# A change to a kernel

A Trainium2 kernel in raw Bass. Each change is traced through the code before it is run; then its result is given, and at the end why.

## The inputs

From the reference program:

~~~python
D_MODEL = 1024
BATCH = 1
SEQ = 512
DEPTH = 1
N_META = 16
D_MIX = D_MODEL
D_SC = D_MIX // 2
D_CF = D_MIX - D_SC
N_GROUPS_SC = 8
N_GROUPS_CF = 8
SC_WIDTH = 3
CF_WIDTH = 31
D_IN = 3 * D_SC + 2 * D_CF
PEER_HEADS = 8
PEER_N_KEYS = 128
PEER_N_EXPERTS = PEER_N_KEYS * PEER_N_KEYS
PEER_D_KEY = 256
PEER_D_HALF = PEER_D_KEY // 2
PEER_TOPK = 16
PEER_CHUNK = 256
EPS = 1e-6
FFN_HIDDEN = 2816
FFN_RESIDUAL_WEIGHT = 0.5
MLA_HEADS = 8
MLA_NOPE_DIM = 64
MLA_ROPE_DIM = 32
MLA_V_DIM = 64
Q_LORA_RANK = 192
KV_LORA_RANK = 128
ROPE_THETA = 10000.0
MAX_POS_OFFSET = 1024
FOX_HEADS = 8
FOX_HEAD_DIM = 64
FOX_WIDTH = FOX_HEADS * FOX_HEAD_DIM
FOX_BF_MIN = 1.0
FOX_BF_MAX = 6.0
MLA_WIDTH = MLA_HEADS * MLA_V_DIM
Q_BLOCK = 128
RMS_EPS = 1e-6
IN_SPLIT_SIZES = (Q_LORA_RANK, KV_LORA_RANK, MLA_ROPE_DIM,
                  FOX_WIDTH, FOX_WIDTH, FOX_WIDTH, FOX_HEADS,
                  D_MODEL, D_MODEL)
IN_WIDTH = sum(IN_SPLIT_SIZES)
_drawn_inputs = setup_inputs
def setup_inputs(seed=0):
    out = dict(first_inputs(seed))
    for name, value in second_inputs(seed + 1).items():
        if name != "x":
            out[name + "_2"] = value
    return out
def setup_inputs(seed=0):
    import zlib
    import numpy as np
    out = dict(_drawn_inputs(seed))
    spreads = {}
    factors = {'cf_ln_b': 2.936,
     'out_norm_g_sc': 3.05,
     'out_norm_g_cf': 2.974,
     'norm_ffn_g': 2.762,
     'ffn1_norm_2': 6.613,
     'mix_norm_2': 8.0,
     'mla_q_lat_norm_2': 8.0,
     'mla_kv_lat_norm_2': 8.0,
     'mla_q_nope_gain_2': 8.0,
     'mla_q_rope_gain_2': 8.0,
     'mla_k_nope_gain_2': 8.0,
     'mla_k_rope_gain_2': 8.0,
     'fox_q_gain_2': 8.0,
     'fox_k_gain_2': 8.0,
     'b_gate_2': 38.303,
     'ffn2_norm_2': 19.834}
    for name, (base, spread) in spreads.items():
        noise = np.random.default_rng([zlib.crc32(name.encode()), seed]).standard_normal(out[name].shape)
        drawn = base * np.exp(spread * noise) if base else spread * noise
        out[name] = __import__('jax').numpy.asarray(drawn.astype(out[name].dtype))
    for name, factor in factors.items():
        out[name] = (out[name] * factor).astype(out[name].dtype)
    return out
~~~

## The kernel

This version passes the check below. Parts that the changes do not touch are left out, as marked.

~~~python
from contextlib import ExitStack
import numpy as np
import concourse.bass as bass
from concourse import mybir
P = 128
F = mybir.dt.float32
U = mybir.dt.uint32
I32 = mybir.dt.int32
R = mybir.dt.float32r
BF = mybir.dt.bfloat16
ALU = mybir.AluOpType
ACT = mybir.ActivationFunctionType
X = mybir.AxisListType.X
EPS = 1e-6
D = 1024
NT = 4
# ... lines 17 to 34 left out
class Engine:
    def __init__(self, sem):
        self.sem, self.n, self.queue, self.seen = sem, 0, [], {}
    def wait(self, *tokens):
        for sem, value in tokens:
            if self.seen.get(id(sem), 0) < value:
                self.seen[id(sem)] = value
                self.queue.append(("wait", sem, value))
    def do(self, fn, *tokens, inc=True):
        self.wait(*tokens)
        self.queue.append(("do", fn, inc))
        if inc:
            self.n += 1
        return (self.sem, self.n)
    def now(self):
        return (self.sem, self.n)
# ... lines 51 to 73 left out
class Slots:
    def __init__(self, bufs):
        self.bufs, self.free, self.at = bufs, [[] for _ in bufs], 0
    def take(self):
        i = next(j % len(self.bufs) for j in range(self.at, self.at + len(self.bufs))
                 if self.free[j % len(self.bufs)] is not None)
        self.at = (i + 1) % len(self.bufs)
        free, self.free[i] = self.free[i], None
        return i, self.bufs[i], free
def program(nc, x, meta, wts, u, v, rows, cols, pos, ident, tri, mask, out, dump=None):
    with ExitStack() as ctx:
# ... lines 85 to 88 left out
        PE, DV, AC, PL, SP = (Engine(sem(n)) for n in ("pe", "dve", "act", "pool", "sp"))
        banks = Slots([ctx.enter_context(nc.psum_tensor(f"bank{i}", [P, 512], F)) for i in range(8)])
# ... lines 91 to 98 left out
        idb = sb("idb", [P, P], BF)
        maskb = sb("maskb", [P, P], BF)
# ... lines 101 to 106 left out
        RAW = NA - 3 * 2048
        LOW = RAW - 2 * 4096
        names = [0]
        def row(name):
            a, n = ROWS[name]
            return rowt[:, a:a + n]
        def col(name, i, rows_=P):
            a, n = COLS[name]
            return colt[0:rows_, a + i:a + i + 1]
        def ar(off, n, dt=F):
            assert off + n <= NA
            names[0] += 1
            return nc.alloc_sbuf_tensor_at(f"a{names[0]}", [P, n], dt, offset=base + 4 * off)[:]
# ... lines 120 to 122 left out
        hbufs = Slots([ar(LOW + 4096 * i, 4096, R).rearrange("p (s n) -> p s n", s=2) for i in range(2)])
# ... lines 124 to 151 left out
        def prefetch():
            while nextw[0] < len(order) and wbufs.free[wbufs.at] is not None:
# ... lines 154 to 156 left out
                loaded[key] = (i, buf, SP.dma(buf[:, 0:n], wts[c, :, 0:n], wsem[i], *free), n)
                nextw[0] += 1
        def weights(name, i):
            prefetch()
            return loaded[(name, i)][0:3]
        def drop(name, i, *tokens):
            slot = loaded.pop((name, i))[0]
            wbufs.free[slot] = list(tokens)
            prefetch()
        halves = {}
        def ahead():
            prefetch()
            while not paused[0] and hbufs.free[hbufs.at] is not None:
                key = next((k for k, _ in order if k in loaded and k[0] not in WHOLE), None)
                if key is None:
                    return
                i, buf, tw, n = loaded[key]
                hi_, hb, free = hbufs.take()
                ta = act(hb[:, 0, 0:n], buf[:, 0:n], ACT.Copy, tw, *free)
                tb = tt(hb[:, 1, 0:n], buf[:, 0:n], hb[:, 0, 0:n].bitcast(F), ALU.subtract, ta, tw, *free, eng=PL)
                halves[key] = (hi_, hb, tb)
                drop(key[0], key[1], tb)
        paused = [False]
        def weights2(name, i):
            ahead()
            return halves[(name, i)]
        def drop2(name, i, tok):
            slot = halves.pop((name, i))[0]
            hbufs.free[slot] = [tok]
            ahead()
# ... lines 187 to 201 left out
        def mm(o, a, b, start, stop, *tokens, inc=False):
            return PE.do(lambda e: e.matmul(o, a, b, start=start, stop=stop), *tokens, inc=inc)
        def tr(o, a, n, *tokens, inc=False):
            return PE.do(lambda e: e.transpose(o, a, idt[0:n, 0:n]), *tokens, inc=inc)
        def mm3(o, a, b, start, stop, *tokens, inc=False):
            mm(o, a[0], b[0], start, False, *tokens)
            mm(o, a[0], b[1], False, False)
            return mm(o, a[1], b[0], False, stop, inc=inc)
        def split(dst, sl, src, *tokens):
            hi_, lo_ = sl(dst[:, 0]), sl(dst[:, 1])
            ta = act(hi_, src, ACT.Copy, *tokens)
            return ta, tt(lo_, src, hi_.bitcast(F), ALU.subtract, ta, *tokens)
        def act(o, i, f, *tokens, **kw):
            return AC.do(lambda e: e.activation(o, i, f, **kw), *tokens)
        def tt(o, a, b, op, *tokens, eng=None):
            return (eng or DV).do(lambda e: e.tensor_tensor(o, a, b, op), *tokens)
        def ts(o, a, s1, s2, op0, op1, *tokens):
            if op1 is None:
                return DV.do(lambda e: e.tensor_scalar(o, a, s1, None, op0), *tokens)
            return DV.do(lambda e: e.tensor_scalar(o, a, s1, s2, op0, op1), *tokens)
        def stt(o, a, s, b, op0, op1, *tokens):
            return DV.do(lambda e: e.scalar_tensor_tensor(out=o, in0=a, scalar=s, in1=b, op0=op0, op1=op1), *tokens)
        def red(o, a, op, *tokens):
            return DV.do(lambda e: e.tensor_reduce(o, a, X, op), *tokens)
        def cp(o, a, *tokens, eng=None):
            return (eng or DV).do(lambda e: e.tensor_copy(o, a), *tokens)
        def acp(o, a, *tokens):
            return act(o, a, ACT.Copy, *tokens)
        csem, xsem = [sem("cs"), 0], [sem("xs"), 0]
        psem = [[sem(f"xs{i}"), 0] for i in range(NT)]
        h0 = ar(17952, 1024)
        t_m = SP.dma(h0[0:16, :], meta, xsem)
        t_x = [SP.dma(resid[:, t, :], x[t * P:(t + 1) * P, :], psem[t]) for t in range(NT)]
        for dst, src in ((idt, ident[0]), (onest, ident[1]), (ones1, ident[2]), (trit, tri), (maskf, mask),
                         (colt, cols), (rowt, rows), (postt, pos)):
            t_c = SP.dma(dst[:], src, csem)
        t_k = DV.do(lambda e: e.memset(mh[:], -0.5))
        t_ib = cp(idb[:], idt[:], t_c)
        t_mb = cp(maskb[:], maskf[:])
        prefetch()
        smat = [0]
        def small(n):
            a = smat[0]
            smat[0] += n
            assert smat[0] <= 1400
            return smalls[:, a:a + n]
# ... lines 248 to 251 left out
        def transpose_tile(src, n, gname, dst, off, ready, free, tmps=None):
# ... lines 253 to 300 left out
        def halves_of(buf, k, kt, sl):
            w = buf.rearrange("p s (k n) -> p s k n", k=k)
            return w[:, 0, kt, sl], w[:, 1, kt, sl]
# ... lines 304 to 336 left out
        for ct in range(4):
            A = proj_pair(("cf", ct), 0, t_xt)
            B = proj_pair(("cf", ct), 1, t_xt)
# ... lines 340 to 352 left out
        for ct in range(4):
            A = proj_pair(("sc", ct), 0, t_xt)
            B = proj_pair(("sc", ct), 1, t_xt)
# ... lines 356 to 382 left out
        def colsum(tiles, sq, ready):
            b, bank, bfree = banks.take()
            for ct in range(4):
                if sq:
                    ready[ct] = act(wide[ct], tiles[ct], ACT.Square, ready[ct], PE.now())
                src = wide[ct] if sq else tiles[ct]
# ... lines 389 to 395 left out
        b, bank, t = colsum([ysc[:, c, :] for c in range(4)], True, list(t_sc))
# ... lines 397 to 401 left out
        b, bank, t = colsum([acc[:, c, :] for c in range(4)], False, list(t_cf))
        for ct in range(4):
            t_cf[ct] = tt(acc[:, ct, :], acc[:, ct, :], bank[:], ALU.subtract, t)
        banks.free[b] = [t_cf[3]]
        b, bank, t = colsum([acc[:, c, :] for c in range(4)], True, list(t_cf))
# ... lines 407 to 410 left out
        b, bank, t = colsum([acc[:, c, :] for c in range(4)], True, list(t_cf))
# ... lines 412 to 415 left out
        def token_product(name, chunks, LT, ready, evac, width=512):
            bk = [banks.take() for _ in range(NT)]
            done = [None] * NT
            total = sum(n for _, n in chunks)
            kt0 = 0
            for c, nk in chunks:
                slot, buf, tw = weights2(name, c)
                for t in range(NT):
                    for k in range(nk):
                        kt = kt0 + k
# ... lines 426 to 435 left out
        def ev_h2(h, t, bank, tok):
            tk = tt(resid[:, t, h * 512:(h + 1) * 512], bank[:], resid[:, t, h * 512:(h + 1) * 512], ALU.add, tok)
# ... lines 438 to 442 left out
        def norm_tile(t, ready, scratch, sfree, dst, rowname):
            s, q, r = small(1), small(1), small(1)
            t1 = act(scratch, resid[:, t, :], ACT.Square, *ready, *sfree, AC.now(), accum_out=s)
            t2 = rsqrt_small(r, s, D, q, t1)
# ... lines 447 to 455 left out
        ready = []
# ... lines 457 to 465 left out
        def scores(h):
            slot, buf, tw = weights("wq", h)
            wv = buf[:].rearrange("p (k n) -> p k n", k=8)
            q = QT[h % 2]
            tq = []
            for s in range(2):
                b, bank, bfree = banks.take()
                for kt in range(8):
                    t = mm(bank[:], wv[:, kt, s * P:(s + 1) * P], HT[:, kt, :], kt == 0, kt == 7, tw, *t_hn, *bfree,
                           inc=(kt == 7))
# ... lines 476 to 479 left out
            for s in range(2):
                b, bank, bfree = banks.take()
# ... lines 482 to 544 left out
        def take_u(n, k):
            r = n % NR
            i, buf, free = ubufs.take()
            tok = PL.gather(buf, u, idx[:, r, k:k + 1], usem[i], *free, routed[n][0], *endq)
# ... lines 549 to 552 left out
        def weigh(n, td):
# ... lines 554 to 559 left out
            t2 = ts(g1[:, 4, :], a, 0.5, sm[:, r, 2:3], ALU.mult, ALU.mult, routed[n][1])
            t2 = tt(g1[:, 3, :], g1[:, 4, :], gat[:, r, :], ALU.mult, t2)
# ... lines 562 to 565 left out
        def take_v(n, k, t_w, bks):
            r = n % NR
            i, buf, free = vbufs.take()
            tok = PL.gather(buf, v, idx[:, r, k:k + 1], vsem[i], *free, *endq)
            di, db, dfree = diag.take()
            ta = act(db, idt[:], ACT.Copy, t_w, *dfree, *endq, scale=wgt[:, r, k:k + 1])
            for h in range(2):
                tp = mm(bks[h][1][:], db, buf[:, h * 512:(h + 1) * 512], n % 8 + k == 0, n % 8 == 7 and k == 15,
# ... lines 574 to 578 left out
        paused[0] = True
# ... lines 580 to 583 left out
        for n in range(-1, N):
# ... lines 585 to 590 left out
            for k in range(16):
# ... lines 592 to 595 left out
                if n >= 0:
                    tp = take_v(n, k, tw_, bks)
# ... lines 598 to 610 left out
        paused[0] = False
        for i in range(2):
            hbufs.free[i] = [PE.now(), DV.now()]
        FT = ar(0, 8192, R).rearrange("p (s k t) -> p s k t", s=2, k=8)
        FTl = lambda kt: (FT[:, 0, kt, :], FT[:, 1, kt, :])
        def norm_all(gname, ready, phase, off):
            got = []
# ... lines 618 to 620 left out
            for t in range(NT):
# ... lines 622 to 624 left out
                t2 = rsqrt_small(r, s, D, q, t1)
# ... lines 626 to 629 left out
        def ffn(f, d, gname, ready, evac, last):
            phase = [PE.now(), DV.now(), AC.now()]
# ... lines 632 to 636 left out
            for part in range(2):
                nf = 12 - 2 * part
                t_h = []
                for c in range(nf):
                    key = 12 * part + c
                    slot, buf, tw = weights2(f, key)
                    bk = []
                    for g in range(2):
                        b, bank, bfree = banks.take()
                        for kt in range(8):
                            t = mm3(bank[:], halves_of(buf, 8, kt, slice(g * P, (g + 1) * P)), FTl(kt), kt == 0, kt == 7,
                                    tw, *tx, *bfree, inc=(kt == 7))
                        bk.append((b, bank, t))
                    drop2(f, key, t)
                    si, sg, sfree = sgs.take()
                    hi_, ht, hfree = hts.take()
                    ta = act(sg, bk[0][1][:], ACT.Silu, bk[0][2], *sfree, *phase)
                    banks.free[bk[0][0]] = [ta]
                    tv = tt(ht, sg, bk[1][1][:], ALU.mult, ta, bk[1][2], *hfree, *phase)
                    banks.free[bk[1][0]] = [tv]
                    sgs.free[si] = [tv]
                    ta, tb = split(H, lambda x: x[:, c, :], ht, tv, *read)
                    hts.free[hi_] = [ta, tb]
                    t_h.append(tb)
                for h in range(2):
                    token_product(d, [(h * 6 + part * 3 + i, min(4, nf - 4 * i)) for i in range(3)],
                                  lambda kt: (H[:, 0, kt, :], H[:, 1, kt, :]), lambda kt: [t_h[kt]],
                                  lambda t, bank, tok: evac(h, t, bank, tok, part == 1))
                read = [PE.now()]
        t_res = [[], [], [], []]
        def ev_res(h, t, bank, tok, last):
            r = resid[:, t, h * 512:(h + 1) * 512]
            tk = stt(r, bank[:], 0.5, r, ALU.mult, ALU.add, tok, *t_res[t])
            t_res[t].append(tk)
            return tk
        ffn("f1", "d1", "g_f1", [[t] for t in t_x2t], ev_res, None)
        if dump == 'x3': return fin([y for x in t_res for y in x])
        phase = [PE.now(), DV.now(), AC.now()]
        tx = norm_all("g_m2", t_res, phase, 17920)
        p1 = [PE.now(), DV.now(), AC.now()]
        LAT = ar(16384, 4 * 360).rearrange("p (t n) -> p t n", t=4)
        TMP = ar(26176, 1024)
        TM2 = ar(27200, 640)
        SIG = ar(8192, 8192).rearrange("p (g t) -> p g t", g=16)
        t_lat = [None] * 4
        def ev_lat(t, bank, tok):
            t_lat[t] = act(LAT[:, t, :], bank[:, 0:360], ACT.Copy, tok, *phase)
            return t_lat[t]
        token_product("lat", [(0, 4), (1, 4)], FTl, tx, ev_lat, width=360)
        LF = small(32).rearrange("p (t h) -> p t h", t=4)
        LA = small(32).rearrange("p (t h) -> p t h", t=4)
        LB = small(32).rearrange("p (t h) -> p t h", t=4)
        CC = small(32).rearrange("p (t h) -> p t h", t=4)
        t1 = tt(LF, LAT[:, :, 352:360], row("bf").unsqueeze(1).to_broadcast([P, 4, 8]), ALU.add, *t_lat)
        t2 = act(LA, LF, ACT.Abs, t1)
        t3 = act(LB, LA, ACT.Exp, t2, scale=-1.0)
        t3 = act(LB, LB, ACT.Ln, t3, bias=1.0)
        t1 = ts(LF, LF, 0.0, None, ALU.min, None, t2)
        t_lf = tt(LF, LF, LB, ALU.subtract, t1, t3)
        b, bank, bfree = banks.take()
        for t in range(NT):
            for j in range(t + 1):
                tok = mm(bank[:, t * 8:t * 8 + 8], (trit if j == t else ones1)[:], LF[:, j, :], j == 0, j == t,
                         t_lf, *bfree, inc=(j == t))
        t_cc = cp(CC, bank[:, 0:32].rearrange("p (t h) -> p t h", t=4), tok)
        banks.free[b] = [t_cc]
        PF = small(4)
        ANG = small(64).rearrange("p (t n) -> p t n", t=4)
        KI = small(64).rearrange("p (t n) -> p t n", t=4)
        RR = small(64).rearrange("p (t n) -> p t n", t=4)
        COS = small(64).rearrange("p (t n) -> p t n", t=4)
        SIN = small(64).rearrange("p (t n) -> p t n", t=4)
        t1 = cp(PF, postt[:], t_c)
        t1 = tt(ANG, PF.unsqueeze(2).to_broadcast([P, 4, 16]), row("inv").unsqueeze(1).to_broadcast([P, 4, 16]),
                ALU.mult, t1)
        MAGIC = 12582912.0
        C1, C2, C3 = 6.28125, 1.9352436065673828e-03, -1.6364641e-07 - 0.0
        two_pi = 6.283185307179586
        C2 = float(np.float32(round((two_pi - C1) * 2 ** 22) / 2 ** 22))
        C3 = float(np.float32(two_pi - C1 - C2))
        t_rope = []
        for dst, shift in ((COS, 0.25), (SIN, 0.0)):
            t2 = ts(KI, ANG, 1.0 / two_pi, shift, ALU.mult, ALU.add, t1)
            t2 = ts(KI, KI, MAGIC, None, ALU.add, None, t2)
            t2 = ts(KI, KI, MAGIC, None, ALU.subtract, None, t2)
            t2 = stt(RR, KI, -C1, ANG, ALU.mult, ALU.add, t2)
            t2 = stt(RR, KI, -C2, RR, ALU.mult, ALU.add, t2)
            t2 = stt(RR, KI, -C3, RR, ALU.mult, ALU.add, t2)
            if shift:
                t2 = ts(RR, RR, two_pi / 4, None, ALU.add, None, t2)
            t2 = ts(RR, RR, 3.1415925, -3.1415925, ALU.min, ALU.max, t2)
            t1 = act(dst, RR, ACT.Sin, t2)
            t_rope.append(t1)
        FQ = ar(22016, 4 * 8 * 66).rearrange("p (t h n) -> p t h n", t=4, h=8)
        QTt = ar(17920, 4096)
        VV = [ar(24128, 2048).rearrange("p (t n) -> p t n", t=4)]
        KT = ar(0, 4096)
        sqb = [TMP[:, 0:512], TMP[:, 512:1024]]
        def head_norm(dst, src, gname, n, scale, tmp, ready, free):
            t1 = act(tmp, src, ACT.Square, *ready, *free, *sq_read, AC.now())
            ss, q, r = small8(), small8(), small8()
            k = src.shape[1]
            t1 = red(ss[:, 0:k], tmp, ALU.add, t1)
            sq_read[:] = [t1]
            t2 = rsqrt_small(r[:, 0:k], ss[:, 0:k], n, q[:, 0:k], t1)
            if scale != 1.0:
                t2 = ts(r[:, 0:k], r[:, 0:k], scale, None, ALU.mult, None, t2)
            t2 = tt(dst, src, r[:, 0:k].unsqueeze(2).to_broadcast([P, k, n]), ALU.mult, t2)
            return tt(dst, dst, row(gname).unsqueeze(1).to_broadcast([P, k, n]), ALU.mult, t2)
        nsm = 12
        sq_read = []
        sm8s = [small(8) for _ in range(nsm)]
        smn = [0]
        def small8():
            smn[0] += 1
            return sm8s[smn[0] % nsm]
        def heads_T(dst, src, n, ready, tiles=range(NT), *free):
            got = []
            for t in tiles:
                for q in range(2):
                    b, bank, bfree = banks.take()
                    for j in range(4):
                        tok = tr(bank[0:n, j * P:(j + 1) * P], src(t)[:, 4 * q + j, :], P, *ready, *bfree,
                                 inc=(j == 3))
                    tok = acp(dst[0:n, 4 * q:4 * q + 4, t * P:(t + 1) * P],
                              bank[0:n, :].rearrange("p (j t) -> p j t", j=4), tok, *free)
                    banks.free[b] = [tok]
                    got.append(tok)
            return got
        t_f = {}
        def ev_fq(which):
            def ev(t, bank, tok):
                if which == "fv":
                    tk = act(VV[0][:, t, :], bank[:], ACT.Copy, tok, *phase)
                    t_f.setdefault(which, []).append(tk)
# ... lines 772 to 782 stand in the diff
                t_f.setdefault(which, []).extend([tk, ta])
                return tk
            return ev
        fqfree = []
        token_product("fqkv", [(0, 4), (1, 4)], FTl, tx, ev_fq("fq"))
        QFT = QTt.rearrange("p (h t) -> p h t", h=8)
        t_qft = heads_T(QFT, lambda t: FQ[:, t], 66, t_f["fq"], range(NT), *p1)
# ... lines 790 to 865 stand in the diff
            a3 = act(TMP[:, 320:352], LAT[:, t, 320:352], ACT.Square, accum_out=qs[:, 8 + t:9 + t])
        qi_, qr_ = small(12), small(12)
        for k, n in ((0, 192), (4, 128), (8, 32)):
            t1 = ts(qi_[:, k:k + 4], qs[:, k:k + 4], 1.0 / n, EPS, ALU.mult, ALU.add, a3)
# ... lines 870 to 889 stand in the diff
            a, b_, c_, d_ = (tmps[:, i * k * 16:(i + 1) * k * 16].rearrange("p (h n) -> p h n", h=k) for i in range(4))
            x1, x2 = src[:, :, 0:16], src[:, :, 16:32]
            t1 = tt(a, x1, c, ALU.mult, *ready, *t_rope)
            t1 = tt(b_, x2, s, ALU.mult)
            t1 = tt(c_, x2, c, ALU.mult)
# ... lines 895 to 972 stand in the diff
        mxfree = [[], []]
        mtmp = [TMP[:, 0:512], TMP[:, 512:1024]]
        t_mt = []
        for hf in range(2):
            A, B = weights2("br", 2 * hf), weights2("br", 2 * hf + 1)
            for j in range(4):
                n = 4 * hf + j
                got = []
                for (slot, buf, tw), yt, rdy in ((A, YMT2, t_yl), (B, YFT2, t_yf2)):
                    b, bank, bfree = banks.take()
                    for kt in range(4):
                        tok = mm3(bank[:], halves_of(buf, 4, kt, slice(j * P, (j + 1) * P)),
                                  (yt[:, 0, kt, :], yt[:, 1, kt, :]), kt == 0, kt == 3, tw, *rdy, *bfree, inc=(kt == 3))
                    got.append((b, bank, tok))
                m = mtmp[n % 2]
                mx_ = MX[:, n % 2, :]
                t1 = tt(m, SIG[:, n, :], got[0][1][:], ALU.mult, got[0][2], t_sig, *p4)
                t2 = tt(mx_, SIG[:, 8 + n, :], got[1][1][:], ALU.mult, got[1][2], *t_yf2, *mxfree[n % 2])
                banks.free[got[0][0]] = [t1]
                banks.free[got[1][0]] = [t2]
                t2 = tt(mx_, mx_, m, ALU.add, t2, t1)
                ta = act(MT[0][:, n, :], mx_, ACT.Copy, t2, *p4)
                tb = tt(MT[1][:, n, :], mx_, MT[0][:, n, :].bitcast(F), ALU.subtract, ta)
                mxfree[n % 2] = [ta, tb]
                t_mt.append(tb)
            drop2("br", 2 * hf, tok)
            drop2("br", 2 * hf + 1, tok)
        t_res4 = [[], [], [], []]
        def ev_wo(h, t, bank, tok):
            r = resid[:, t, h * 512:(h + 1) * 512]
            tk = tt(r, bank[:], r, ALU.add, tok)
            t_res4[t].append(tk)
            return tk
        for h in range(2):
            token_product("wo", [(2 * h, 4), (2 * h + 1, 4)], lambda kt: (MT[0][:, kt, :], MT[1][:, kt, :]), t_mt,
# ... lines 1008 to 1010 left out
        def ev_out(h, t, bank, tok, last):
            r = resid[:, t, h * 512:(h + 1) * 512]
            tk = stt(r, bank[:], 0.5, r, ALU.mult, ALU.add, tok, *t_res[t])
            t_res[t].append(tk)
            if last:
                SP.dma(out[t * P:(t + 1) * P, h * 512:(h + 1) * 512], r, osem, tk)
            return tk
        ffn("f2", "d2", "g_f2", t_res4, ev_out, None)
        finish()
def arrange(i):
    a = {k: np.asarray(v) for k, v in i.items()}
    n = NCHUNK
    w = np.zeros((n, P, 2048), np.float32)
    def put(name, k, block):
        kt = -(-block.shape[0] // P)
        dst = w[CHUNKS[name][0] + k]
        for j in range(kt):
# ... lines 1028 to 1030 left out
    for c in range(4):
        s = slice(c * P, (c + 1) * P)
        put("cf", c, np.concatenate([wi[:, 1536:2048][:, s], wi[:, 2048:2560][:, s]], 1))
        put("sc", c, np.concatenate([wi[:, 0:512][:, s], wi[:, 1024:1536][:, s]], 1))
    for c in range(2):
        put("bg", c, wi[:, 512 + 256 * c:768 + 256 * c])
# ... lines 1037 to 1044 left out
    put("keys", 0, np.transpose(a["peer_sub_keys"][0], (3, 0, 1, 2)).reshape(P, 2048))
    for f, d, s in (("f1", "d1", "ffn1"), ("f2", "d2", "ffn2")):
        for c in range(22):
            put(f, c, np.concatenate([a[s + w_][0][:, c * P:(c + 1) * P] for w_ in ("_w_gate_2", "_w_up_2")], 1))
        token_major(d, a[s + "_w_down_2"][0])
    w2 = a["w_in_2"][0]
    lat = np.concatenate([w2[:, 0:352], w2[:, 1888:1896]], 1)
# ... lines 1052 to 1054 left out
    for c in range(8):
        put("gate", c, w2[:, 1896 + 256 * c:2152 + 256 * c])
    put("qb", 0, a["mla_w_qb_2"][0])
    put("kvb", 0, a["mla_w_kvb_2"][0])
    for hf in range(2):
        put("br", 2 * hf, a["w_branch_mla_2"][0][:, hf * 512:(hf + 1) * 512])
        put("br", 2 * hf + 1, a["w_branch_fox_2"][0][:, hf * 512:(hf + 1) * 512])
    token_major("wo", a["w_o_2"][0])
    rows = np.zeros((P, NROW), np.float32)
    half = 16
    inv = (np.float32(10000.0) ** (-np.arange(half, dtype=np.float32) / np.float32(half))).astype(np.float32)
    for name, v in (("g_ffn", a["norm_ffn_g"][0]), ("g_fin", a["final_norm_g"]), ("qn", a["mla_q_nope_gain_2"][0]),
                    ("qr", a["mla_q_rope_gain_2"][0]), ("kn", a["mla_k_nope_gain_2"][0]),
                    ("kr", a["mla_k_rope_gain_2"][0]), ("fq", a["fox_q_gain_2"][0]), ("fk", a["fox_k_gain_2"][0]),
                    ("bf", a["fox_b_f_2"][0]), ("inv", inv), ("iota", np.arange(16, dtype=np.float32))):
        at, m = ROWS[name]
        rows[:, at:at + m] = v[None, :]
    cols = np.zeros((P, NCOL), np.float32)
    def putc(name, v):
        at, m = COLS[name]
        cols[:, at:at + m] = v
    for name, v in (("g_mix", a["norm_mix_g"][0]), ("cf_b", a["cf_conv_b"][0]), ("ln_g", a["cf_ln_g"][0]),
                    ("ln_b", a["cf_ln_b"][0]), ("g_sc", a["out_norm_g_sc"][0]), ("g_cf", a["out_norm_g_cf"][0]),
                    ("g_f1", a["ffn1_norm_2"][0]), ("g_m2", a["mix_norm_2"][0]), ("g_f2", a["ffn2_norm_2"][0]),
                    ("g_kv", a["mla_kv_lat_norm_2"][0]), ("bg", a["b_gate_2"][0].reshape(-1))):
        putc(name, v.reshape(-1, P).T)
    for name, v in (("sc", a["sc_conv_w"][0]), ("cf", a["cf_conv_w"][0])):
        k = v.shape[0]
        putc(name, v.T.reshape(4, P, k).transpose(1, 0, 2).reshape(P, 4 * k))
    ql = a["mla_q_lat_norm_2"][0]
    at = COLS["g_ql"][0]
    cols[:, at] = ql[0:P]
    cols[0:64, at + 1] = ql[P:192]
    eye = np.eye(P, dtype=np.float32)
    k = np.arange(P)
    return {
        "x": np.ascontiguousarray(a["x"][0]), "meta": np.ascontiguousarray(a["meta_tokens"]), "wts": w,
        "u": np.ascontiguousarray(a["peer_u"][0]), "v": np.ascontiguousarray(a["peer_v"][0]), "rows": rows, "cols": cols,
# ... lines 1093 to 1099 stand in the diff
    from concourse.bass_utils import run_bass_kernel_spmd as _run
    nc = _bacc.Bacc("TRN2", target_bir_lowering=False, num_devices=1)
    arrays, args = {}, {}
    for name, a in arrange(inputs).items():
        arrays[f"in_{name}"] = a
        args[name] = nc.dram_tensor(f"in_{name}", a.shape, mybir.dt.from_np(a.dtype), kind="ExternalInput").ap()
    out = nc.dram_tensor("out_0", (512, 1024), F, kind="ExternalOutput").ap()
    program(nc, out=out, **args)
    r = _run(nc, [arrays], core_ids=[0])
    return r.results[0]["out_0"].reshape(1, 512, 1024)
~~~

## The check

Each version is built for the chip and then run in the instruction-level simulator with its race detector on. The run must end, and the outputs must be finite and agree with the reference within bounds. A version can fail by a data race, a semaphore race, a deadlock, NaN or inf, wrong values, a read of memory that it has not written, or a refusal by the build. The simulator fills memory that was never written with NaN and refuses most reads of bytes that still belong to an earlier tile.

## Change 1, to the kernel above

~~~diff
--- before.py
+++ after.py
@@ -772,11 +772,11 @@
                     return tk
                 src = bank[:].rearrange("p (h n) -> p h n", h=8)
                 d = FQ[:, t, :, :]
-                tk = head_norm(d[:, :, 0:64], src, which, 64, 0.125 if which == "fq" else 1.0,
+                tk = head_norm(d[:, :, 0:64], src, which, 64, -0.125 if which == "fq" else 1.0,
                                sqb[t % 2].rearrange("p (h n) -> p h n", h=8), [tok], phase + fqfree)
                 if which == "fq":
-                    ta = cp(d[:, :, 64:65], CC[:, t, :].unsqueeze(2), t_cc)
-                    ta = DV.do(lambda e: e.memset(d[:, :, 65:66], 1.0))
+                    ta = ts(d[:, :, 64:65], CC[:, t, :].unsqueeze(2), -1.0, None, ALU.mult, None, t_cc)
+                    ta = DV.do(lambda e: e.memset(d[:, :, 65:66], -1.0))
                 else:
                     ta = ts(d[:, :, 65:66], CC[:, t, :].unsqueeze(2), -1.0, None, ALU.mult, None, t_cc)
                     ta = DV.do(lambda e: e.memset(d[:, :, 64:65], 1.0))
@@ -790,76 +790,7 @@
         fqfree.extend([PE.now()])
         token_product("fqkv", [(2, 4), (3, 4)], FTl, tx, ev_fq("fk"))
         token_product("fqkv", [(4, 4), (5, 4)], FTl, tx, ev_fq("fv"))
-        for c in range(8):
-            slot, buf, tw = weights2("gate", c)
-            for j in range(2):
-                gi = 2 * c + j
-                b, bank, bfree = banks.take()
-                for kt in range(8):
-                    t = mm3(bank[:], halves_of(buf, 8, kt, slice(j * P, (j + 1) * P)), FTl(kt), kt == 0, kt == 7,
-                            tw, *bfree, inc=(kt == 7))
-                t_sig = act(SIG[:, gi, :], bank[:], ACT.Sigmoid, t, *phase, bias=col("bg", gi))
-                banks.free[b] = [t_sig]
-            drop2("gate", c, t)
-        KFT = KT.rearrange("p (h t) -> p h t", h=8)
-        t_kft = heads_T(KFT, lambda t: FQ[:, t], 66, t_f["fk"], range(NT), PE.now())
-        YM = ar(22016, 2048).rearrange("p (t n) -> p t n", t=4)
-        PB = Slots([ar(5632 + 512 * i, 512) for i in range(2)])
-        PTB = Slots([ar(6656 + 512 * i, 512) for i in range(2)])
-        mx = [small(8) for _ in range(2)]
-        nm = [small(8) for _ in range(2)]
-        ls = [small(8) for _ in range(2)]
-        li = [small(8) for _ in range(2)]
-        t_lse = [[], []]
-        def attention(QTv, KTv, n, V, ready, first):
-            got = []
-            for i in range(NT):
-                w = (i + 1) * P
-                ob, obank, ofree = banks.take()
-                a = i % 2
-                t_prev = list(t_lse[a])
-                for h in range(8):
-                    b, bank, bfree = banks.take()
-                    mm(bank[:, 0:w], QTv[0:n, h, i * P:w], KTv[0:n, h, 0:w], True, False, *ready, *bfree)
-                    t = mm(bank[:, i * P:w], idb[:], maskb[:], False, True, t_ib, t_mb, inc=True)
-                    t1 = red(mx[a][:, h:h + 1], bank[:, 0:w], ALU.max, t, *t_prev)
-                    t1 = ts(nm[a][:, h:h + 1], mx[a][:, h:h + 1], -1.0, None, ALU.mult, None, t1)
-                    pi, pb, pfree = PB.take()
-                    t2 = act(pb[:, 0:w], bank[:, 0:w], ACT.Exp, t1, *pfree, *first, bias=nm[a][:, h:h + 1],
-                             accum_out=ls[a][:, h:h + 1])
-                    banks.free[b] = [t2]
-                    b2, bank2, bfree2 = banks.take()
-                    for j in range(i + 1):
-                        t = tr(bank2[:, j * P:(j + 1) * P], pb[:, j * P:(j + 1) * P], P, t2, *bfree2, inc=(j == i))
-                    PB.free[pi] = [t]
-                    qi, pt, qfree_ = PTB.take()
-                    t = cp(pt[:, 0:w], bank2[:, 0:w], t, *qfree_, *first)
-                    banks.free[b2] = [t]
-                    for j in range(i + 1):
-                        tp = mm(obank[:, h * 64:h * 64 + 64], pt[:, j * P:(j + 1) * P], V(j, h), j == 0, j == i,
-                                t, *ofree, inc=(j == i))
-                    PTB.free[qi] = [tp]
-                t1 = DV.do(lambda e, a=a: e.reciprocal(li[a], ls[a]), t2)
-                t1 = tt(YM[:, i, :].rearrange("p (h n) -> p h n", h=8), obank[:].rearrange("p (h n) -> p h n", h=8),
-                        li[a].unsqueeze(2).to_broadcast([P, 8, 64]), ALU.mult, tp, t1, *first)
-                banks.free[ob] = [t1]
-                t_lse[a] = [t1]
-                got.append(t1)
-            return got
-        def y_T(dst, ready):
-            got = []
-            for t in range(NT):
-                b, bank, bfree = banks.take()
-                for j in range(4):
-                    tok = tr(bank[:, j * P:(j + 1) * P], YM[:, t, j * P:(j + 1) * P], P, *ready, *bfree, inc=(j == 3))
-                tok = acp(dst[:, :, t * P:(t + 1) * P], bank[:].rearrange("p (j t) -> p j t", j=4), tok)
-                banks.free[b] = [tok]
-                got.append(tok)
-            return got
         qs = small(12)
-        t_ql = []
-        QLT = ar(4096, 1024).rearrange("p (k t) -> p k t", k=2)
-        KLT = ar(5120, 512)
         for t in range(NT):
             a1 = act(TMP[:, 0:192], LAT[:, t, 0:192], ACT.Square, DV.now(), PE.now(), AC.now(), accum_out=qs[:, t:t + 1])
             a2 = act(TMP[:, 192:320], LAT[:, t, 192:320], ACT.Square, accum_out=qs[:, 4 + t:5 + t])
@@ -870,20 +801,6 @@
             t2 = tt(qr_[:, k:k + 4], qi_[:, k:k + 4], mh[:, 0:4], ALU.pow, t1, eng=PL)
         KR = small(128).rearrange("p (t n) -> p t n", t=4)
         KR2 = small(128).rearrange("p (t n) -> p t n", t=4)
-        for t in range(NT):
-            t3 = ts(LAT[:, t, 0:192], LAT[:, t, 0:192], qr_[:, t:t + 1], None, ALU.mult, None, t2)
-            t4 = ts(LAT[:, t, 192:320], LAT[:, t, 192:320], qr_[:, 4 + t:5 + t], None, ALU.mult, None)
-            t5 = stt(KR[:, t, :], LAT[:, t, 320:352], qr_[:, 8 + t:9 + t], row("kr"), ALU.mult, ALU.mult)
-            b, bank, bfree = banks.take()
-            tr(bank[:, 0:P], LAT[:, t, 0:128], P, t3, t4, *bfree)
-            tr(bank[0:64, P:2 * P], LAT[:, t, 128:192], P)
-            tok = tr(bank[:, 2 * P:3 * P], LAT[:, t, 192:320], P, inc=True)
-            sl = slice(t * P, (t + 1) * P)
-            ta = act(QLT[:, 0, sl], bank[:, 0:P], ACT.Copy, tok, scale=col("g_ql", 0))
-            ta = act(QLT[0:64, 1, sl], bank[0:64, P:2 * P], ACT.Copy, scale=col("g_ql", 1, 64))
-            ta = act(KLT[:, sl], bank[:, 2 * P:3 * P], ACT.Copy, scale=col("g_kv", 0))
-            banks.free[b] = [ta]
-            t_ql.append(ta)
         def rope(dst, src, k, t, ready, tmps):
             c = COS[:, t, :].unsqueeze(1).to_broadcast([P, k, 16])
             s = SIN[:, t, :].unsqueeze(1).to_broadcast([P, k, 16])
@@ -895,78 +812,206 @@
             t1 = tt(d_, x1, s, ALU.mult)
             t2 = tt(dst[:, :, 0:16], a, b_, ALU.subtract, t1)
             return tt(dst[:, :, 16:32], c_, d_, ALU.add, t1)
-        RT = TM2[:, 0:512]
+        RT = TMP[:, 384:896]
         t_kr = []
         for t in range(NT):
+            t3 = ts(LAT[:, t, 0:192], LAT[:, t, 0:192], qr_[:, t:t + 1], None, ALU.mult, None, t2)
+            t4 = ts(LAT[:, t, 192:320], LAT[:, t, 192:320], qr_[:, 4 + t:5 + t], None, ALU.mult, None)
+            t5 = stt(KR[:, t, :], LAT[:, t, 320:352], qr_[:, 8 + t:9 + t], row("kr"), ALU.mult, ALU.mult)
             t_kr.append(rope(KR2[:, t:t + 1, :], KR[:, t:t + 1, :], 1, t, [t5] + t_kr, RT))
-        foxr = t_qft + t_kft
+        for c in range(8):
+            slot, buf, tw = weights2("gate", c)
+            for j in range(2):
+                gi = 2 * c + j
+                b, bank, bfree = banks.take()
+                for kt in range(8):
+                    t = mm3(bank[:], halves_of(buf, 8, kt, slice(j * P, (j + 1) * P)), FTl(kt), kt == 0, kt == 7,
+                            tw, *bfree, inc=(kt == 7))
+                t_sig = act(SIG[:, gi, :], bank[:], ACT.Sigmoid, t, *phase, bias=col("bg", gi))
+                banks.free[b] = [t_sig]
+            paused[0] = c >= 6
+            drop2("gate", c, t)
+        KFT = KT.rearrange("p (h t) -> p h t", h=8)
+        t_kft = heads_T(KFT, lambda t: FQ[:, t], 66, t_f["fk"], range(NT), PE.now())
+        YM = Slots([ar(22016 + 512 * i, 512) for i in range(2)])
+        PB = Slots([ar(5632 + 512 * i, 512) for i in range(2)])
+        PTB = Slots([ar(6656 + 512 * i, 512) for i in range(2)])
+        mx = [small(8) for _ in range(2)]
+        ls = [small(8) for _ in range(2)]
+        li = [small(8) for _ in range(2)]
+        t_lse = [[], []]
+        class Item:
+            pass
+        def look(m):
+            m.w = w = (m.i + 1) * P
+            if m.h == 0:
+                m.blk.ob = banks.take()
+            b, bank, bfree = banks.take()
+            mm(bank[:, 0:w], m.Q[0:m.n, m.h, m.i * P:w], m.K[0:m.n, m.h, 0:w], True, False, *m.ready(), *bfree)
+            t = mm(bank[:, m.i * P:w], idb[:], maskb[:], False, True, t_ib, t_mb, inc=True)
+            a, h = m.a, m.h
+            t1 = red(mx[a][:, h:h + 1], bank[:, 0:w], ALU.min, t, *t_lse[a])
+            m.pi, m.pb, pfree = PB.take()
+            m.t = act(m.pb[:, 0:w], bank[:, 0:w], ACT.Exp, t1, *pfree, *m.first, bias=mx[a][:, h:h + 1], scale=-1.0,
+                      accum_out=ls[a][:, h:h + 1])
+            banks.free[b] = [m.t]
+        def turn(m):
+            b, bank, bfree = banks.take()
+            for j in range(m.i + 1):
+                t = tr(bank[:, j * P:(j + 1) * P], m.pb[:, j * P:(j + 1) * P], P, m.t, *bfree, inc=(j == m.i))
+            PB.free[m.pi] = [t]
+            m.qi, m.pt, qfree_ = PTB.take()
+            m.t2 = cp(m.pt[:, 0:m.w], bank[:, 0:m.w], t, *qfree_, *m.first)
+            banks.free[b] = [m.t2]
+        def mix(m):
+            ob, obank, ofree = m.blk.ob
+            for j in range(m.i + 1):
+                tp = mm(obank[:, m.h * 64:m.h * 64 + 64], m.pt[:, j * P:(j + 1) * P], m.V(j, m.h), j == 0, j == m.i,
+                        m.t2, *ofree, inc=(j == m.i))
+            PTB.free[m.qi] = [tp]
+            if m.h == 7:
+                a = m.a
+                t1 = DV.do(lambda e: e.reciprocal(li[a], ls[a]), m.t)
+                yi, ym, yfree = YM.take()
+                t1 = tt(ym.rearrange("p (h n) -> p h n", h=8), obank[:].rearrange("p (h n) -> p h n", h=8),
+                        li[a].unsqueeze(2).to_broadcast([P, 8, 64]), ALU.mult, tp, t1, *yfree, *m.first)
+                banks.free[ob] = [t1]
+                t_lse[a] = [t1]
+                m.blk.y = (yi, ym, t1)
+        def finish_block(m):
+            yi, ym, t1 = m.blk.y
+            b, bank, bfree = banks.take()
+            for j in range(4):
+                tok = tr(bank[:, j * P:(j + 1) * P], ym[:, j * P:(j + 1) * P], P, t1, *bfree, inc=(j == 3))
+            YM.free[yi] = [tok]
+            banks.free[b] = m.done(m.i, bank[:].rearrange("p (j t) -> p j t", j=4), tok)
+        t_ql = []
+        QLT = ar(4096, 1024).rearrange("p (k t) -> p k t", k=2)
+        KLT = ar(5120, 512)
+        pg = PE.now()
+        for t in range(NT):
+            b, bank, bfree = banks.take()
+            tr(bank[:, 0:P], LAT[:, t, 0:128], P, t3, t4, *bfree)
+            tr(bank[0:64, P:2 * P], LAT[:, t, 128:192], P)
+            tok = tr(bank[:, 2 * P:3 * P], LAT[:, t, 192:320], P, inc=True)
+            sl = slice(t * P, (t + 1) * P)
+            ta = act(QLT[:, 0, sl], bank[:, 0:P], ACT.Copy, tok, pg, scale=col("g_ql", 0))
+            ta = act(QLT[0:64, 1, sl], bank[0:64, P:2 * P], ACT.Copy, scale=col("g_ql", 1, 64))
+            ta = act(KLT[:, sl], bank[:, 2 * P:3 * P], ACT.Copy, scale=col("g_kv", 0))
+            banks.free[b] = [ta]
+            t_ql.append(ta)
         p2 = [PE.now(), DV.now(), AC.now()]
-        t_ym = attention(QFT, KFT, 66, lambda j, h: VV[0][:, j, h * 64:h * 64 + 64], foxr + t_f["fv"], p2)
         assert 27840 + 2048 <= LOW
         YFT = ar(27840, 2048).rearrange("p (k t) -> p k t", k=4)
-        t_yf = y_T(YFT, t_ym)
-        p3 = [PE.now(), DV.now(), AC.now()]
-        slot, buf, tw = weights("qb", 0)
-        wv = buf[:, 0:1536].rearrange("p (k n) -> p k n", k=2)
-        QM = [ar(16384 + 768 * i, 768).rearrange("p (h n) -> p h n", h=8) for i in range(2)]
-        QMT, KMT = QFT, KFT
-        t_qmt, t_kmt, qmfree = [], [], [[], []]
-        HSQ = TMP[:, 0:768]
-        for t in range(NT):
-            for h in range(2):
-                b, bank, bfree = banks.take()
-                mm(bank[:, 0:384], QLT[:, 0, t * P:(t + 1) * P], wv[:, 0, h * 384:(h + 1) * 384], True, False,
-                   tw, *t_ql, *bfree)
-                tok = mm(bank[:, 0:384], QLT[0:64, 1, t * P:(t + 1) * P], wv[0:64, 1, h * 384:(h + 1) * 384], False, True,
-                         inc=True)
-                src = bank[:, 0:384].rearrange("p (h n) -> p h n", h=4)
-                dst = QM[t % 2][:, 4 * h:4 * h + 4, :]
-                tmp = TMP[:, 0:384].rearrange("p (h n) -> p h n", h=4)
-                sc = 96.0 ** -0.5
-                tk = head_norm(dst[:, :, 0:64], src[:, :, 0:64], "qn", 64, sc, tmp[:, :, 0:64], [tok], p3 + [DV.now()] + qmfree[t % 2])
-                tk = head_norm(dst[:, :, 64:96], src[:, :, 64:96], "qr", 32, sc, tmp[:, :, 64:96], [tok],
-                               p3 + [DV.now()])
-                banks.free[b] = [tk]
-                rt = TM2[:, 512:640].rearrange("p (h n) -> p h n", h=4)
-                tk = cp(rt, dst[:, :, 64:96], tk)
-                tk = rope(dst[:, :, 64:96], rt, 4, t, [tk], RT)
-            t_qmt += heads_T(QMT, lambda t: QM[t % 2], 96, [tk], [t], *p3)
-            qmfree[t % 2] = [PE.now()]
-        drop("qb", 0, tok)
-        slot, buf, tw = weights("kvb", 0)
-        t_km, t_vm = [], []
-        VM = VV[0]
-        for t in range(NT):
-            for h in range(2):
-                b, bank, bfree = banks.take()
-                tok = mm(bank[:], KLT[:, t * P:(t + 1) * P], buf[:, h * 512:(h + 1) * 512], True, True, tw, *bfree,
-                         inc=True)
-                src = bank[:].rearrange("p (h n) -> p h n", h=4)
-                dst = QM[t % 2][:, 4 * h:4 * h + 4, :]
-                tv = act(VM[:, t, h * 256:(h + 1) * 256].rearrange("p (h n) -> p h n", h=4), src[:, :, 64:128],
-                         ACT.Copy, tok)
-                t_vm.append(tv)
-                tmp = TMP[:, 0:256].rearrange("p (h n) -> p h n", h=4)
-                tk = head_norm(dst[:, :, 0:64], src[:, :, 0:64], "kn", 64, 1.0, tmp, [tok], [DV.now()] + qmfree[t % 2])
-                tk2 = cp(dst[:, :, 64:96], KR2[:, t, :].unsqueeze(1).to_broadcast([P, 4, 32]), *t_kr)
-                banks.free[b] = [tk, tv]
-                t_km = [tk, tk2]
-            t_kmt += heads_T(KMT, lambda t: QM[t % 2], 96, t_km, [t], *p3)
-            qmfree[t % 2] = [PE.now()]
-        drop("kvb", 0, tok)
-        t_ym = attention(QMT, KMT, 96, lambda j, h: VM[:, j, h * 64:h * 64 + 64], t_qmt + t_kmt + t_vm, [PE.now(), AC.now(), DV.now()])
         YMT2 = ar(0, 4096, R).rearrange("p (s k t) -> p s k t", s=2, k=4)
         YFT2 = ar(17920, 4096, R).rearrange("p (s k t) -> p s k t", s=2, k=4)
-        t_yl, t_yf2 = [], []
-        pa = PE.now()
+        QMT = ar(LOW, 4096).rearrange("p (h t) -> p h t", h=8)
+        KMT = ar(LOW + 4096, 4096).rearrange("p (h t) -> p h t", h=8)
+        VM = [ar(a, 512) for a in (7680, 23040, 23552, 27200)]
+        QM = [ar(16384 + 768 * i, 768).rearrange("p (h n) -> p h n", h=8) for i in range(2)]
+        t_mla = [[] for _ in range(NT)]
+        t_yf, t_yl, t_yf2, foxend = [], [], [], []
+        def prepare():
+            sbq, bq, twq = weights("qb", 0)
+            sbk, bk, twk = weights("kvb", 0)
+            wv = bq[:, 0:1536].rearrange("p (k n) -> p k n", k=2)
+            free = [[], []]
+            sc = -(96.0 ** -0.5)
+            n = 0
+            for t in range(NT):
+                a, n = n % 2, n + 1
+                tks = []
+                for h in range(2):
+                    b, bank, bfree = banks.take()
+                    mm(bank[:, 0:384], QLT[:, 0, t * P:(t + 1) * P], wv[:, 0, h * 384:(h + 1) * 384], True, False,
+                       twq, *t_ql, *bfree)
+                    tok = mm(bank[:, 0:384], QLT[0:64, 1, t * P:(t + 1) * P], wv[0:64, 1, h * 384:(h + 1) * 384],
+                             False, True, inc=True)
+                    if t == 3 and h == 1:
+                        drop("qb", 0, tok)
+                    src = bank[:, 0:384].rearrange("p (h n) -> p h n", h=4)
+                    dst = QM[a][:, 4 * h:4 * h + 4, :]
+                    tmp = TMP[:, 0:384].rearrange("p (h n) -> p h n", h=4)
+                    tk = head_norm(dst[:, :, 0:64], src[:, :, 0:64], "qn", 64, sc, tmp[:, :, 0:64], [tok],
+                                   p2 + [DV.now()] + free[a])
+                    tk = head_norm(dst[:, :, 64:96], src[:, :, 64:96], "qr", 32, sc, tmp[:, :, 64:96], [tok],
+                                   p2 + [DV.now()])
+                    banks.free[b] = [tk]
+                    yield
+                    rt = TMP[:, 896:1024].rearrange("p (h n) -> p h n", h=4)
+                    tk = cp(rt, dst[:, :, 64:96], tk, DV.now())
+                    tks.append(rope(dst[:, :, 64:96], rt, 4, t, [tk], RT))
+                    yield
+                t_mla[t] += heads_T(QMT, lambda _: QM[a], 96, tks, [t], *p2)
+                free[a] = [PE.now()]
+                a, n = n % 2, n + 1
+                tks = []
+                for h in range(2):
+                    b, bank, bfree = banks.take()
+                    tok = mm(bank[:], KLT[:, t * P:(t + 1) * P], bk[:, h * 512:(h + 1) * 512], True, True, twk, *bfree,
+                             inc=True)
+                    if t == 3 and h == 1:
+                        drop("kvb", 0, tok)
+                    src = bank[:].rearrange("p (h n) -> p h n", h=4)
+                    dst = QM[a][:, 4 * h:4 * h + 4, :]
+                    tv = act(VM[t][:, h * 256:(h + 1) * 256].rearrange("p (h n) -> p h n", h=4), src[:, :, 64:128],
+                             ACT.Copy, tok, *p2)
+                    tmp = TMP[:, 0:256].rearrange("p (h n) -> p h n", h=4)
+                    tk = head_norm(dst[:, :, 0:64], src[:, :, 0:64], "kn", 64, 1.0, tmp, [tok], [DV.now()] + free[a])
+                    tk2 = cp(dst[:, :, 64:96], KR2[:, t, :].unsqueeze(1).to_broadcast([P, 4, 32]), *t_kr)
+                    banks.free[b] = [tk, tv]
+                    tks += [tk, tk2]
+                    t_mla[t].append(tv)
+                    yield
+                t_mla[t] += heads_T(KMT, lambda _: QM[a], 96, tks, [t], *p2)
+                free[a] = [PE.now()]
+                yield
+        def fox_done(i, bv, tok):
+            t_yf.append(acp(YFT[:, :, i * P:(i + 1) * P], bv, tok, *p2))
+            return [t_yf[-1]]
+        def mla_done(i, bv, tok):
+            got = split(YMT2, lambda d: d[:, :, i * P:(i + 1) * P], bv, tok, *foxend)
+            t_yl.extend(got)
+            return list(got)
+        items = []
+        foxr = t_qft + t_kft + t_f["fv"]
+        for which in range(2):
+            for i in range(NT):
+                blk = Item()
+                for h in range(8):
+                    m = Item()
+                    m.i, m.h, m.a, m.blk = i, h, i % 2, blk
+                    if which == 0:
+                        m.Q, m.K, m.n, m.first, m.done, m.ready = QFT, KFT, 66, p2, fox_done, lambda: foxr
+                        m.V = lambda j, h: VV[0][:, j, h * 64:h * 64 + 64]
+                    else:
+                        m.Q, m.K, m.n, m.first, m.done = QMT, KMT, 96, p2, mla_done
+                        m.ready = lambda i=i: [y for x in t_mla[:i + 1] for y in x]
+                        m.V = lambda j, h: VM[j][:, h * 64:h * 64 + 64]
+                    items.append(m)
+        prep = prepare()
+        for n in range(len(items) + 4):
+            if n < len(items):
+                look(items[n])
+            if 1 <= n <= len(items):
+                turn(items[n - 1])
+            if n < 30:
+                next(prep, None)
+            elif n == 30:
+                for _ in prep:
+                    pass
+            if 2 <= n < len(items) + 2:
+                mix(items[n - 2])
+            if n == 33:
+                foxend.append(PE.now())
+            if n >= 4 and items[n - 4].h == 7:
+                finish_block(items[n - 4])
         for k in range(4):
-            t_yf2 += split(YFT2, lambda d: d[:, k, :], YFT[:, k, :], *t_yf, pa)
-        for t in range(NT):
-            b, bank, bfree = banks.take()
-            for j in range(4):
-                tok = tr(bank[:, j * P:(j + 1) * P], YM[:, t, j * P:(j + 1) * P], P, *t_ym, *bfree, inc=(j == 3))
-            t_yl += split(YMT2, lambda d: d[:, :, t * P:(t + 1) * P], bank[:].rearrange("p (j t) -> p j t", j=4), tok, pa)
-            banks.free[b] = t_yl[-2:]
+            t_yf2 += split(YFT2, lambda d: d[:, k, :], YFT[:, k, :], *t_yf, *foxend)
+        for i in range(2):
+            hbufs.free[i] = [PE.now()]
+        paused[0] = False
+        ahead()
         p4 = [PE.now(), DV.now(), AC.now()]
         MT = [ar(a, 4096, R).rearrange("p (k t) -> p k t", k=8) for a in (4096, 22016)]
         MX = ar(27840, 1024).rearrange("p (s t) -> p s t", s=2)
@@ -1093,7 +1138,7 @@
         "pos": np.ascontiguousarray(a["positions_2"][0].reshape(NT, P).T),
         "ident": np.stack([eye, np.full((P, P), 1.0 / 512, np.float32), np.ones((P, P), np.float32)]),
         "tri": (k[:, None] <= k[None, :]).astype(np.float32),
-        "mask": np.where(k[None, :] <= k[:, None], 0.0, -1e30).astype(np.float32),
+        "mask": np.where(k[None, :] <= k[:, None], 0.0, 1e30).astype(np.float32),
     }
 def kernel(**inputs):
     import concourse.bacc as _bacc
~~~

### Trace

**Step 1, the diff in order.**
- ev_fq: the fq gain is -0.125, column 64 is -CC, column 65 is -1.
- The old gate loop, `attention`, `y_T`, `nm` and the QLT block are removed or moved.
- The LAT scaling and KR rope move before the gates; RT moves from TM2 to TMP[384:896].
- Gate loop: `paused[0] = c >= 6`.
- YM becomes two slots. New `look`, `turn`, `mix`, `finish_block` form a pipeline.
- QMT and KMT move to LOW, VM becomes four pieces, and `prepare` is a generator.
- The final splits use foxend, then hbufs is released. The mask becomes +1e30.

**Step 2, signs.** Fox: q64·k64 = -CCq, and q65·k65 = (-1)(-CCk) = +CCk, so the bank holds the negated logit. `sc = -(96.0 ** -0.5)` negates both MLA parts. `ALU.min` over the bank gives -max(s). `Exp, bias=mx, scale=-1.0` computes exp(s - max). Masked places hold about +1e30, min ignores them and exp gives 0. The `scale != 1.0` branch fires for negative values. The sign flips are complete.

**Step 3, early LAT work.** Does rope scratch meet the squares? The acts write TMP[0:352], RT starts at 384, and with k=1 it spans 384..448. sqb leftovers there were read by DV reductions; the first rope op waits t5, a later DV token. The scaling waits the pool token t2, whose input waited a3, so the squares have read LAT. Next trip: t5 lies behind the previous rope and is waited on. The later transposes use t3 and t4 from t=3; neither name is rebound by the gate loop, and these DV values cover trips 0 to 2.

**Step 4, weights.** Could a conversion land in LOW while QMT and KMT live there? There are two hbufs. Drop of gate 5 has paused False and converts gate 7. At c=6 the slots hold 6 and 7; paused becomes True before `drop2`, so `ahead` only prefetches. At c=7 `halves` already has key 7. Its raw slot was dropped at conversion, so three raw buffers can serve qb, kvb and the next chunk. The order list is left out. QMT and KMT copies wait p2, whose PE.now() follows the last gate matmul, and those matmuls waited the Pool write. The drops of qb and kvb at t=3, h=1 carry the last reading matmul's token.

**Step 5, map in words.** KFT 0..4096, QLT ..5120, KLT ..5632, PB ..6656, PTB ..7680, VM[0] ..8192, SIG ..16384. QM 16384..17920 lies on LAT (..17824). QFT ..22016, YM 22016..23040, VM[1] ..23552, VM[2] ..24064, VV 24128..26176, TMP ..27200, VM[3] 27200..27712, YFT 27840..29888, asserted at most LOW. QMT and KMT fill LOW..RAW. No live pair overlaps.
First writes over old contents: YM, VM[1] and VM[2] lie on FQ, and p2 follows the KFT transposes. PB, PTB and VM[0] lie on FT and take p2. QLT and KLT take pg, which follows all gate matmuls. QM over LAT: the first Square waits p2 after the LAT transposes, and the DV write follows through `red`. TM2 has no printed user left.

**Step 6, `prepare`.** Yields per tile: four for Q, three for K, so 28 in all; `next` is called for n=0..29, and n=30 drains. item 32 is looked at in n=32, so `t_mla` is full. Q always uses QM[0], K uses QM[1]; each reuse waits free[a], PE.now() after its transposes. Is `rt` safe? It occupies TMP[896:1024]; rope k=4 uses 384..640, squares 0..384. `cp(rt,..., tk, DV.now())` trails the earlier rope. Squares wait `sq_read` and AC.now(). tk2 writes columns 64:96 on DV after a chain that waited free[a].
PSUM bank: in Q the second Square waits DV.now(), after the first DV read. In K the tv read stands before the Square on ScalarE, and DV reads follow the Square's token. ScalarE's queue is strict FIFO as the Trainium skill's PSUM page states, so the bank is not read by both at once.

**Step 7, pipeline slots.** n=0: look(0) takes an ob bank and PB0. n=1: look(1) takes PB1, turn(0) frees PB0 and takes PTB0. n=2: look(2) takes PB0 with the transpose token, turn(1) takes PTB1, mix(0) frees PTB0. Does PTB run out? Turn(2) at n=3 takes PTB0, already freed. Obank: block 1's is taken at n=8 while block 0's lives until mix(7) at n=9; two held, plus transient banks released before any yield, within eight. Last trip n=67 calls finish_block for item 63. YM is taken at item+2 and released at item+4; blocks are eight apart.
All tokens are emitted before their waits, so emission order is a valid execution order and no cycle forms.

**Step 8, statistics.** mx, ls and li have two versions. Could block i+2 overwrite ls[a] before the reciprocal? Its look(h=0) is nine trips after look(h=7) of block i, whose mix ran two trips after and set t_lse[a]. red waits that token, and Exp waits red. At the fox/MLA seam i goes 3 to 0 and a goes 1 to 0, still alternating. The reciprocal waits m.t of h=7, the last Exp of that block. The two look reads are ordered: red on DV, then Exp waits t1.

**Step 9, obank accumulation.** Each head's first matmul starts a group and clears bits across the bank. mix finishes one head's j loop before another starts there, so finished columns keep their data. Look and turn use other banks.

**Step 10, output overlays.** YMT2 covers KFT. foxend is set at n=33 after mix(31); the last KFT read was look(31). The first mla_done is item 39, n=43, and its act waits foxend; DV waits the act. YFT2 covers QFT and is written after the loop with foxend and t_yf. MLA reads QMT in LOW, so it does not touch either. mla_done frees its bank with both readers.

**Step 11, exit.** hbufs.free becomes PE.now(), past all QMT and KMT reads, then `ahead` converts br 0 and 1. MT[0] over PB, PTB and VM[0], and MT[1] over YM, VM and VV, wait p4. MX over YFT waits t_yf2. The smalls shrink by 16 columns with nm removed, so the 1400 assertion is safe.

**Step 12, weighing.** No printed line yields a fault. The riskiest access is QMT/KMT over the hbufs, closed by `paused[0] = c >= 6`, by p2 on entry and by `hbufs.free[i] = [PE.now()]` on exit. Next is YMT2 over KFT, closed by foxend. The unseen order list and rsqrt_small leave a residue. The forecast is a pass.

Verdict before the run: it passes the check (chance of passing: 87 in 100).

### Result

The version passed the check.

## Why change 1 passed

A near version read memory that it had not written, or went out of bounds:

~~~text
RuntimeError: Attempt to read data for sbuf tensor a4_52 (id: 23) accessed memory that's potentially conflicting with
  - a106_154 (line 119, 
~~~

From that version to this one:

~~~diff
--- before.py
+++ after.py
@@ -830,5 +830,5 @@
                 t_sig = act(SIG[:, gi, :], bank[:], ACT.Sigmoid, t, *phase, bias=col("bg", gi))
                 banks.free[b] = [t_sig]
-            paused[0] = c == 7
+            paused[0] = c >= 6
             drop2("gate", c, t)
         KFT = KT.rearrange("p (h t) -> p h t", h=8)
~~~

The easiest place to break is the new home of `QMT` and `KMT`: `ar(LOW, 4096)` and `ar(LOW + 4096, 4096)` lie exactly on the two buffers of `hbufs`. Any weight half converted there before attention and read after it is overwritten.

`drop2("gate", 5, t)` converts gate 7, so `halves` then holds gates 6 and 7. `drop2("gate", 6, t)` frees a slot and calls `ahead()`. With `paused[0] = c >= 6` the flag is already set, so nothing is converted. The near version's `c == 7` left it clear on that drop. `ahead()` could then put the next loaded chunk outside `WHOLE`, likely `("br", 0)`, into the freed slot. `QMT` or `KMT` later took those bytes, and the `br` matmuls would read the half under its old tensor.

The message fits: a read of `a4_52`, likely an `hbufs` buffer, meets `a106_154`, likely one of the two new tensors. It names neither buffer by role. The rule that a read may not touch bytes another tensor has taken comes from the checker.

The old kernel kept `QMT, KMT = QFT, KFT`, away from LOW, and needed no pause here. On entry `p2` orders the new writes behind the gate matmuls. On exit `hbufs.free[i] = [PE.now()]` precedes `paused[0] = False` and `ahead()`.

The trace in hindsight. The forecast was right. Step 4 decided it: it tested whether a conversion could land in LOW and walked the drops of gates 5, 6 and 7 with the right slot contents. Step 11 closed the exit side. Recounted: 28 yields, `finish_block` for item 63 at n=67, the first `mla_done` at n=43, and 16 columns saved. Step 4's three raw buffers and the chunk that follows kvb rest on left-out lines, as step 12 partly says; `rsqrt_small` is also unseen. The pass settles, for the simulator, the doubts about raw-slot supply, the sign flips and the overlays in the arena. Any run on a chip: not run.

To carry over. When tensors are placed over buffers that a run-ahead helper fills, find the drop after which its next item would outlive the overlay, and check that the pause flag is set before that drop's call.
